# A change to a kernel

A Trainium2 kernel in raw Bass. Each change is traced through the code before it is run; then its result is given, and at the end why.

## The inputs

From the reference program:

~~~python
D_MODEL = 1024
BATCH = 1
SEQ = 256
DEPTH = 2
HG_HEADS = 4
HG_DK = 128
HG_DV = 128
HG_F = HG_HEADS * HG_DK
HG_V = HG_HEADS * HG_DV
HG_CHUNK = 64
SB_HEADS = 8
SB_DH = 64
SB_W = SB_HEADS * SB_DH
SB_BLOCK = 128
PEER_HEADS = 8
PEER_NKEYS = 128
PEER_N = PEER_NKEYS * PEER_NKEYS
PEER_DKEY = 128
PEER_TOPK = 16
PEER_TOK_BLOCK = 16
DN_ALPHA = (2.0 * DEPTH) ** 0.25
DN_BETA = (8.0 * DEPTH) ** -0.25
LN_EPS = 1e-5
RMS_EPS = 1e-6
IN_SIZES = (HG_F, HG_F, HG_V, HG_V, SB_W, SB_W, SB_W, D_MODEL, D_MODEL)
IN_WIDTH = sum(IN_SIZES)
IN_SPLITS = tuple(int(s) for s in np.cumsum(IN_SIZES)[:-1])
GRID_W = 64
CTX_LEN = 256
N_MIXERS = 2
N_HEADS = 16
N_KV_HEADS = 4
HEAD_DIM = D_MODEL // N_HEADS
GROUP = N_HEADS // N_KV_HEADS
Q_DIM = N_HEADS * HEAD_DIM
KV_DIM = N_KV_HEADS * HEAD_DIM
WINDOW = 128
BLOCK = 128
ROPE_THETA = 10000.0
ROPE_QUARTER = HEAD_DIM // 4
CONV_WIDTH = 3
D_FF = 2816
N_MOD = 9
NEG_INF = -1e30
HALF_STEP = 0.5
_drawn_inputs = setup_inputs
def setup_inputs(seed=0):
    out = dict(first_inputs(seed))
    for name, value in second_inputs(seed + 1).items():
        if name != "x":
            out[name + "_2"] = value
    return out
def setup_inputs(seed=0):
    import zlib
    import numpy as np
    out = dict(_drawn_inputs(seed))
    spreads = {}
    factors = {'b_ada': 4.563, 'lb_logits': 8.0, 'hg_norm_g': 32.316, 'attn_sink_2': 8.0}
    for name, (base, spread) in spreads.items():
        noise = np.random.default_rng([zlib.crc32(name.encode()), seed]).standard_normal(out[name].shape)
        drawn = base * np.exp(spread * noise) if base else spread * noise
        out[name] = jnp.asarray(drawn.astype(out[name].dtype))
    for name, factor in factors.items():
        out[name] = (out[name] * factor).astype(out[name].dtype)
    return out
~~~

## The kernel

This version passes the check below. Parts that the changes do not touch are left out, as marked.

~~~python
import math
from contextlib import ExitStack
import numpy as np
import concourse.bass as bass
from concourse import mybir
F32 = mybir.dt.float32
U32 = mybir.dt.uint32
F32R = mybir.dt.float32r
ALU = mybir.AluOpType
ACT = mybir.ActivationFunctionType
AX_X = mybir.AxisListType.X
P = 128
D = 1024
KC = D // P
SEQ = 256
# ... lines 16 to 21 left out
SB_HEADS = 8
SB_DH = 64
PEER_HEADS = 8
TOPK = 16
# ... lines 26 to 36 left out
ADA_FIRST = 4
BESIDE_MIXERS = (12, 10)
MOD_BESIDE = 2
LEVELS = (64, 32, 16, 8, 4, 2, 1)
STRIP = 32
# ... lines 42 to 44 left out
V_BMOD = 0
# ... lines 46 to 51 left out
        self.sem = sem
        self.base = 0
    def at(self, k):
        return self.base + k
class Steps:
    def __init__(self, eng, count):
        self.eng, self.count, self.n = eng, count, count.base
    def tick(self, ins):
        ins.then_inc(self.count.sem, 1)
        self.n += 1
        self.count.base = self.n
    def wait(self):
        self.eng.wait_ge(self.count.sem, self.n)
    def link(self, ins):
        self.tick(ins)
        self.wait()
    def loop(self, turns, per_turn, body):
        start = self.n
        with self.eng.Fori(0, turns) as i:
            self.n = start + i * per_turn
            body(i)
        self.n = self.count.base = start + turns * per_turn
# ... lines 74 to 112 left out
        self.order, self.landed_before, self.tiles = order, landed_before, 0
class WeightStream:
    SLOTS = 4
    def __init__(self, raw, hi, lo, whole, landed, hi_made, lo_made, used, whole_used):
        self.raw, self.hi, self.lo, self.whole = raw, hi, lo, whole
# ... lines 118 to 124 left out
        self.issued = 0
    def add(self, name, n, chunks, cols, source, split=True, last=None, deep=False):
# ... lines 127 to 152 left out
    def group(self, after=0):
        at = self.now + after
        return self.groups[at] if 0 <= at < len(self.groups) else None
    def split_before(self, g):
        return sum(o.n for o in self.groups if o.split and o.first < g.first)
    def whole_before(self, g):
        return sum(o.n for o in self.groups if not o.split and o.first < g.first)
# ... lines 160 to 171 left out
        at = g.starts(t, 2 * half)
# ... lines 173 to 176 left out
    def load(self, sp, g, t, j, turn):
        depth = len(g.run.order)
        slot, _ = g.place(t, j, turn)
        for half in range(2):
# ... lines 181 to 187 left out
            dst = self.part(g, t, slot, half, c0, c1).rearrange("p (c n) -> p c n", n=g.cols)
            sp.dma_start(dst, g.source(t, c0, c1)).then_inc(self.landed[2 * slot + half], 32)
# ... lines 190 to 216 left out
        self.issued = 2
# ... lines 218 to 224 left out
    def split_hi(self, act, tile, quarters=range(QUARTERS)):
# ... lines 226 to 228 left out
        before = self.groups[self.groups.index(g) - 1]
# ... lines 230 to 280 left out
        unit, at = 2 * t + c0 // 4, c0 % 4
# ... lines 282 to 287 left out
def _build(nc, ctx, a, out):
# ... lines 289 to 309 left out
    before = sb("before", [P, P])
    before_neg = sb("before_neg", [P, P])
# ... lines 312 to 325 left out
    ps = ctx.enter_context(nc.psum_tensor("ps", [P, 4, 1024], F32))
# ... lines 327 to 330 left out
    def begin_parts(name, size, dt=F32R, side_size=0):
# ... lines 332 to 334 left out
        if side_size:
            side = inner.enter_context(nc.sbuf_tensor(f"side_{name}", [P, side_size], F32))
# ... lines 337 to 347 left out
        at, out_ = 0, []
# ... lines 349 to 364 left out
    vec_step = signal("vec_step")
    act_step = signal("act_step")
# ... lines 367 to 384 left out
    turned = signal("turned")
# ... lines 386 to 389 left out
    sb_lost = signal("stick_losses_made")
    sb_summed = signal("stick_losses_summed")
    sb_left = signal("stick_rest_made")
    sb_weighed = signal("stick_weights_made")
    sb_valued = signal("stick_values_summed")
    sb_kept = signal("stick_values_kept")
# ... lines 396 to 406 left out
    summed = signal("summed")
# ... lines 408 to 443 left out
    mod_rows = signal("mod_rows")
# ... lines 445 to 483 left out
        at = MOD_BESIDE * l
# ... lines 485 to 535 left out
    with nc.Block(no_gpsimd_drain=True) as block:
# ... lines 537 to 541 left out
        def _(dve):
            dve.wait_ge(act_step.sem, act_step.base)
# ... lines 544 to 561 left out
    def project_features(pe, t, bank, x_parts, j=None, turn=None, arrive=None):
# ... lines 563 to 634 left out
    def ada_modulation(l):
        n = ADA_FIRST
        dst, bias = adacol[:, l, :], vcol[:, 0, V_BADA + 48 * l:V_BADA + 48 * (l + 1)]
# ... lines 638 to 640 left out
        with nc.Block(no_gpsimd_drain=True) as block:
            @block.sync
            def _(sp):
                weights.feed(sp)
                for dst, src in ((tri, "k_tri"), (before, "k_before"), (before_neg, "k_before_neg"),
                                 (level_mask, "k_levels")):
                    sp.dma_start(dst[:], a[src]).then_inc(late_loaded.sem, 16)
# ... lines 648 to 685 left out
            def _(dve):
                def tile(t, j, turn):
                    if j == 1:
                        for back in (1, 0):
# ... lines 690 to 692 left out
                            dve.tensor_tensor(dst[:, at], ps[:, 1 - back, 512:516], bias[:, at],
# ... lines 694 to 699 left out
    def first_features(scale, shift, full):
        def register(block):
            split_first = weights.first_tile(weights.group())
            @block.scalar
            def _(act):
                act.wait_ge(cols_ready.sem, cols_ready.at(1))
                act.wait_ge(pe_done.sem, pe_done.at(1))
                for pair in range(KC // 2):
                    for c in (2 * pair, 2 * pair + 1):
                        ins = act.activation(full[:, c, :],
                                             ps[:, 2 + c // 4, c % 4 * SEQ:(c % 4 + 1) * SEQ],
                                             ACT.Identity, bias=shift(c), scale=scol[:, c:c + 1])
# ... lines 712 to 715 left out
            def _(dve):
                v = Steps(dve, vec_step)
                dve.tensor_scalar(scol[:], scale, 1.0, None, ALU.add).then_inc(cols_ready.sem, 1)
                weights.split_lo(dve, split_first, (0,))
                for pair in range(KC // 2):
# ... lines 721 to 723 left out
                    dve.tensor_tensor(hT_lo[:, at, :], full[:, at, :], hT_hi[:, at, :].bitcast(F32),
                                      ALU.subtract).then_inc(pair_split.sem, 1)
# ... lines 726 to 741 left out
    def context_norm(scale, shift, gain, full, experts, heads):
        normed = y_tok
        with nc.Block(no_gpsimd_drain=True) as block:
# ... lines 745 to 754 left out
            def _(act):
                s_ = Steps(act, act_step)
                for t in range(TT):
                    s_.link(act.activation(normed[:, t, :], z_tok[:, t, :], ACT.Square,
                                           accum_out=stat[:, t:t + 1]))
                act.activation(stat[:, 2:4], stat[:, 0:2], ACT.Sqrt, bias=eps[:], scale=1.0 / D) \
                   .then_inc(act_ready.sem, 1)
                act.wait_ge(vec_ready.sem, vec_ready.at(1))
                for t in range(TT):
                    act.activation(normed[:, t, :], z_tok[:, t, :], ACT.Copy,
                                   scale=stat[:, 4 + t:5 + t]).then_inc(act_ready.sem, 1)
                act.wait_ge(cols_ready.sem, cols_ready.at(1))
                for t in range(TT):
                    act.wait_ge(pe_done.sem, pe_done.at(t + 1))
                    for c in range(KC):
                        act.activation(full[:, c, t * P:(t + 1) * P], ps[:, t, c * P:(c + 1) * P],
                                       ACT.Identity, bias=shift(c), scale=scol[:, c:c + 1])
            @block.vector
            def _(dve):
                dve.scalar_tensor_tensor(out=scol[:], in0=scale, scalar=1.0, in1=gain,
# ... lines 775 to 786 left out
    def broadcast_row(pe, column, unit):
        for c in range(KC):
            mm = pe.matmul(ps[:, unit, c * P:(c + 1) * P], column(c).to_broadcast([P, P]), ident[:],
                           start=True, stop=True)
        return mm
    def input_projection(l, qa, sg, km, ia, ga, qb, kb, vb, B, cleared, beside_columns, entry):
# ... lines 793 to 796 left out
        with nc.Block(no_gpsimd_drain=True) as block:
# ... lines 798 to 812 left out
            def _(act):
                for t in range(n):
                    split_ahead(act=act, tile=(t, t % 2, t // 2))
                    if t == 1:
                        product_wait(act, t)
                        act.activation(sg.rearrange("p h t -> p (h t)"), ps[:, t % 2, :], ACT.Sigmoid)
                        act.activation(km.rearrange("p h t -> p (h t)"), ps[:, t % 2, :],
                                       ACT.Sigmoid, scale=-1.0).then_inc(unit_free[t % 2].sem, 1)
                    elif t == 3:
# ... lines 822 to 825 left out
                    elif t == 5:
# ... lines 827 to 830 left out
            def _(dve):
# ... lines 832 to 840 left out
                if l:
                    renew(dve, Steps(dve, vec_step), 1)
                for t in range(n):
                    split_ahead(dve=dve, tile=(t, t % 2, t // 2))
                    if t == 0:
                        for ap in cleared:
                            dve.memset(ap, 0.0)
                        beside_columns(dve, Steps(dve, vec_step))
# ... lines 849 to 866 left out
                    else:
                        dst = flat.get(t, tokens.get(t)).rearrange("p h t -> p (h t)")
                        dve.tensor_copy(dst, ps[:, t % 2, :]).then_inc(unit_free[t % 2].sem, 1)
        forget_scaled.base += 1
        forget_logged.base += 1
        act_ready.base += 1
        units_used(n)
        weights.end()
    class StickBreaking:
        GROUPS = SB_HEADS // 2
        WIDTH = SEQ + P
        def __init__(self, qb, kb, vb, obT, Y, L, S):
            self.qb, self.kb, self.vb, self.obT = qb, kb, vb, obT
# ... lines 880 to 888 stand in the diff
                    at = slice(64 * n, 64 * n + 64)
                    mm = pe.matmul(self.bank[n][:, cols], self.kb[at, g, keys], self.qb[at, g, queries],
                                   start=True, stop=True)
            mm.then_inc(sb_scored.sem, 1)
        def sums(self, pe, g):
            pe.wait_ge(sb_lost.sem, sb_lost.at(g + 1))
            for n in range(2):
                u, L = self.bank[n], self.L
                pe.matmul(u[:, 0:SEQ], tri[:], L[:, n, 0:SEQ], start=True, stop=False)
                pe.matmul(u[:, P:SEQ], ones[:], L[:, n, SEQ:], start=False, stop=True)
                mm = pe.matmul(u[:, SEQ:], tri[:], L[:, n, SEQ:], start=True, stop=True)
# ... lines 900 to 919 stand in the diff
            act.wait_ge(sb_left.sem, sb_left.at(g + 1))
            act.activation(self.S, self.S, ACT.Exp).then_inc(sb_weighed.sem, 1)
        def losses(self, dve, v, g):
            L = self.L
# ... lines 924 to 950 stand in the diff
        def keep_gate(act, t):
# ... lines 952 to 959 stand in the diff
            def _(sp):
# ... lines 961 to 981 stand in the diff
                    for b in range(blocks):
                        mm = pe.matmul(ps[:, (n + 1) % 2, b * P:(b + 1) * P],
# ... lines 984 to 999 stand in the diff
                        b = h * TT + t
                        dst = ps[:, 1, t * 512 + h * P:t * 512 + (h + 1) * P]
                        mm = pe.matmul(dst, scores[:, b * P:(b + 1) * P], ia[:, t, h * P:(h + 1) * P],
                                       start=True, stop=(t == 0))
                        if t == 1:
                            mm = pe.matmul(dst, cross[:, h * P:(h + 1) * P],
                                           ia[:, 0, h * P:(h + 1) * P], start=False, stop=True)
                mm.then_inc(pe_done.sem, 1)
                stick.values(pe, NL // 2)
            def between(pe, pair):
                if pair == 2:
                    pe.wait_ge(vec_ready.sem, vec_ready.at(4 + NL))
                    for h in range(HG_HEADS):
                        for t in range(TT):
                            mm = pe.transpose(ps[:, 0, h * SEQ + t * P:h * SEQ + (t + 1) * P],
# ... lines 1015 to 1028 stand in the diff
                act.activation(stat[:, 8:16], stat[:, 0:8], ACT.Sqrt).then_inc(act_ready.sem, 1)
                beside.keep_rows(act)
            @block.vector
            def _(dve):
                v = Steps(dve, vec_step)
                q_all = qa.rearrange("p h t -> p (h t)")
                k_all = km.rearrange("p h t -> p (h t)")
                def take(n):
                    dve.wait_ge(pe_done.sem, pe_done.at(n + 1))
                    mask = level_mask[:, n, :].unsqueeze(1).to_broadcast([P, blocks, P])
                    v.link(dve.copy_predicated(
                        scores.rearrange("p (b t) -> p b t", t=P), mask,
                        ps[:, n % 2, :].rearrange("p (b t) -> p b t", t=P)))
                for n, m in enumerate(LEVELS):
                    nb = 1024 // (2 * m)
                    def halves(ap):
                        r = ap.rearrange("p (b two m) -> p b two m", two=2, m=m)
                        return r[:, :, 0, :], r[:, :, 1, :]
                    b_lo, b_hi = halves(B)
                    e_lo, e_hi = halves(E)
                    mid = b_lo[:, :, m - 1:m].to_broadcast([P, nb, m])
# ... lines 1050 to 1060 stand in the diff
                        dve.wait_ge(pe_done.sem, pe_done.at(n + 1))
                    v.link(dve.tensor_tensor(halves(qe)[1], halves(q_all)[1], e_hi, ALU.mult))
                    dve.tensor_tensor(halves(ke)[0], halves(k_all)[0], e_lo, ALU.mult) \
                       .then_inc(vec_ready.sem, 1)
                    dve.wait_ge(vec_ready.sem, vec_ready.at(1 + n))
                    if n % 2:
                        stick.rest(dve, v, n // 2)
                tiles = [ap.rearrange("p (h t m) -> p h t m", t=TT, m=P) for ap in (B, E, qe, ke, q_all, k_all)]
                tb, te, tq, tk, tqa, tka = tiles
# ... lines 1070 to 1077 stand in the diff
                dve.tensor_tensor(tk[:, :, 0, :], tka[:, :, 0, :], te[:, :, 0, :], ALU.mult) \
                   .then_inc(vec_ready.sem, 1)
                take(NL)
                stick.rest(dve, v, NL // 2)
                dve.wait_ge(pe_done.sem, pe_done.at(NL + 2))
                dve.tensor_copy(cross[:], ps[:, 0, 0:512]).then_inc(vec_ready.sem, 1)
                dve.wait_ge(pe_done.sem, pe_done.at(NL + 3))
                o_flat = o.rearrange("p t n -> p (t n)")
                dve.tensor_copy(o_flat, ps[:, 1, :]).then_inc(outputs_kept.sem, 1)
                dve.wait_ge(outputs_kept.sem, outputs_kept.at(1))
# ... lines 1088 to 1093 left out
                dve.wait_ge(act_ready.sem, act_ready.at(2 + NL))
                v.link(dve.reciprocal(stat[:, 16:24], stat[:, 8:16]))
                o_heads = o_flat.rearrange("p (b e) -> p b e", e=P)
                dve.tensor_tensor(o_heads, o_heads,
                                  stat[:, 16:24].unsqueeze(2).to_broadcast([P, 8, P]), ALU.mult) \
                   .then_inc(vec_ready.sem, 1)
                stick.keep(dve, v, NL // 2)
                dve.wait_ge(pe_done.sem, pe_done.at(4 + NL))
                for part in range(2):
                    for h in range(HG_HEADS):
                        gain = vcol[:, 3, V_HGG + 4 * l + h:V_HGG + 4 * l + h + 1]
                        src = ps[:, 0, h * SEQ:(h + 1) * SEQ]
                        if part == 0:
                            v.tick(dve.tensor_scalar(oaT[0][:, h, :], src, gain, None, ALU.mult))
                        else:
                            dve.scalar_tensor_tensor(
                                out=oaT[1][:, h, :], in0=src, scalar=gain,
                                in1=oaT[0][:, h, :].bitcast(F32), op0=ALU.mult, op1=ALU.subtract) \
                               .then_inc(outputs_split.sem, 1)
                    if part == 0:
                        v.wait()
                weights.split_lo(dve, ahead)
                beside.add_biases(dve, v)
# ... lines 1117 to 1152 left out
        cols_ready.base += 1 + NL
        vec_ready.base += 4 + NL
        act_ready.base += 2 + NL
        pe_done.base += 4 + NL
        stick.end()
        beside.end_phase()
    def residual_norm(dve, act_, v, pieces, gate, gain, shift):
# ... lines 1160 to 1175 left out
        for t in range(TT):
            v.link(dve.tensor_scalar(x_tok[:, t, :], x_tok[:, t, :], stat[:, 2 * t:2 * t + 1],
                                     stat[:, 8 + t:9 + t], ALU.subtract, ALU.mult))
            v.link(dve.tensor_tensor(x_tok[:, t, :], x_tok[:, t, :], gain, ALU.mult))
            v.tick(dve.tensor_tensor(x_tok[:, t, :], x_tok[:, t, :], shift, ALU.add))
    def load_rows(sp, l, k):
        sp.dma_start(rows[:, 1, :], a["ln_g"][l, k:k + 1, :].to_broadcast([P, D])) \
          .then_inc(loaded.sem, 16)
        sp.dma_start(rows[:, 2, :], a["ln_b"][l, k:k + 1, :].to_broadcast([P, D])) \
          .then_inc(loaded.sem, 16)
    def merge(block, l, oaT, obT, gates):
# ... lines 1187 to 1212 left out
        def _(dve):
            v = Steps(dve, vec_step)
            def split(pair):
                at = slice(2 * pair, 2 * pair + 2)
                dve.wait_ge(merged_rounded.sem, merged_rounded.at(pair + 1))
                dve.tensor_tensor(hT_lo[:, at, :], own[:, at, :], hT_hi[:, at, :].bitcast(F32),
                                  ALU.subtract).then_inc(merged_split.sem, 1)
# ... lines 1220 to 1247 left out
    def output_projection(block, l, ready, scale, shift, full):
# ... lines 1249 to 1276 left out
        def _(act):
# ... lines 1278 to 1286 left out
            for pair in range(KC // 2):
                act.wait_ge(pair_turned.sem, pair_turned.at(pair + 1))
                for c in (2 * pair, 2 * pair + 1):
                    ins = act.activation(full[:, c, :],
                                         ps[:, 2 + c // 4, c % 4 * SEQ:(c % 4 + 1) * SEQ],
                                         ACT.Identity, bias=bcol[:, c:c + 1],
                                         scale=scol[:, c:c + 1])
                ins.then_inc(pair_modulated.sem, 1)
        @block.vector
        def _(dve):
            v = Steps(dve, vec_step)
            def residual(t, k):
# ... lines 1299 to 1305 left out
                v.tick(dve.bn_stats(stat[:, at:at + 6], x_tok[:, t, cols]))
            split_ahead(dve=dve, tile=(0, 0, 0))
            v.tick(dve.scalar_tensor_tensor(out=bcol[:], in0=scale, scalar=1.0, in1=offset,
                                            op0=ALU.add, op1=ALU.mult))
            v.link(dve.scalar_tensor_tensor(out=scol[:], in0=scale, scalar=1.0, in1=gain,
# ... lines 1311 to 1315 left out
            for t in range(TT):
# ... lines 1317 to 1321 left out
                v.wait()
# ... lines 1323 to 1328 left out
                for part in range(1 + t):
                    n = D // (1 + t)
                    cols = slice(part * n, (part + 1) * n)
                    dve.tensor_scalar(normed[:, t, cols], x_tok[:, t, cols],
                                      stat[:, 2 * t:2 * t + 1], stat[:, 8 + t:9 + t],
                                      ALU.subtract, ALU.mult).then_inc(x_normed.sem, 1)
            for pair in range(KC // 2):
# ... lines 1336 to 1338 left out
                dve.tensor_tensor(hT_lo[:, at, :], full[:, at, :], hT_hi[:, at, :].bitcast(F32),
                                  ALU.subtract).then_inc(pair_split.sem, 1)
# ... lines 1341 to 1365 left out
    def peer_queries(block, l, hf_tok, pqT, keys, keysT, sc, arrive):
# ... lines 1367 to 1421 left out
        def _(dve):
            v = Steps(dve, vec_step)
# ... lines 1424 to 1427 left out
                v.link(dve.tensor_tensor(hf_tok[:, t, :], y_tok[:, t, :], rows[:, 0, :], ALU.mult))
                v.link(dve.tensor_tensor(hf_tok[:, t, :], hf_tok[:, t, :], rows[:, 1, :], ALU.add))
        keys_loaded.base += 32
        pe_done.base += 6
        act_ready.base += 4
        weights.end()
    class SideModulation:
        HOME = STRIP - 3
        def __init__(self, conditions, targets):
            self.conditions, self.targets = conditions, targets
# ... lines 1438 to 1444 stand in the diff
            v.tick(dve.tensor_copy(self.wide[:, :, self.HOME:self.HOME + self.conditions],
                                   cond[:, :, 0:self.conditions]))
        def halves(self, pe, first, last):
            for n in range(first, min(last, 2 * self.tiles)):
                t, half = n // 2, n % 2
                if half == 0:
                    self.sections = weights.sections(pe, t, t % 2, t // 2)
                start, chunks, (part,) = next(self.sections)
                at = self.HOME - self.conditions * t
                mm = strip_products(pe, 3, start, part, chunks, self.wide[:, :, at:at + STRIP], t == 0)
                weights.section_done(mm)
        def keep_rows(self, act):
            product_wait(act, self.tiles - 1)
            act.copy(self.row, ps[:, 3, 0:512]).then_inc(mod_rows.sem, 1)
        def turn_rows(self, pe):
            pe.wait_ge(mod_rows.sem, mod_rows.at(1))
            for b in range(4):
                mm = pe.matmul(self.turned[:, b, :], self.row[:, b * P:(b + 1) * P], strip_sum[:],
                               start=True, stop=True)
            mm.then_inc(mod_turned.sem, 1)
        def add_biases(self, dve, v):
            dve.wait_ge(mod_turned.sem, mod_turned.at(1))
            first = 0
            for n, kind, dst, bias in self.targets:
                k = dst.shape[2]
                for t in range(n):
                    at = self.conditions * (first + t) + kind
                    cols = slice(4 * t, 4 * t + 4)
                    v.tick(dve.tensor_tensor(dst[:, cols, :], self.turned[:, :, at:at + k],
                                             bias[:, cols].unsqueeze(2).to_broadcast([P, 4, k]),
# ... lines 1475 to 1516 left out
    def peer_select(l, sc, best, bestf, cand, pos, p12, eq, sel, steps, bend, index, gate, experts,
                    heads):
        tall = eq[:, 0, 0:PEER_HEADS * TOPK].rearrange("p (h k) -> p h k", k=TOPK)
        def top16_pair(dve, v, one, other):
            def both(step):
                for each in (one, other):
                    v.tick(step(*each))
            def both_after(step):
                for each in (one, other):
                    dve.wait_ge(vec_step.sem, v.n - 1)
                    v.tick(step(*each))
            both(lambda values, idx, scores: dve.max(values[:, 0:8], scores))
            both_after(lambda values, idx, scores: dve.max_index(idx[:, 0:8], values[:, 0:8], scores))
            both_after(lambda values, idx, scores: dve.match_replace(scores, values[:, 0:8], scores,
                                                                    -3.0e38))
            both_after(lambda values, idx, scores: dve.max(values[:, 8:16], scores))
            both_after(lambda values, idx, scores: dve.max_index(idx[:, 8:16], values[:, 8:16],
                                                                scores))
        weights.begin(f"mod{l}")
        pairs = weights.group().n // 2
        tiles, mod_tensor, mod_scalar = modulation_programs(
            l, rows[:, 0, :].rearrange("k (u n) -> k u n", u=2))
        with nc.Block(no_gpsimd_drain=True) as block:
# ... lines 1540 to 1558 left out
            def _(dve):
                v = Steps(dve, vec_step)
# ... lines 1561 to 1567 left out
                for t in range(TT):
# ... lines 1569 to 1574 left out
                    v.wait()
                    v.link(dve.tensor_copy(bestf, pos))
                    b = best.rearrange("p (h two) k -> p h two k", two=2)
                    v.tick(dve.tensor_tensor(
                        cand[:, :, 0:TOPK],
                        b[:, :, 0, 0:1].to_broadcast([P, PEER_HEADS, TOPK]), b[:, :, 1, :], ALU.add))
                    below = [P, PEER_HEADS, TOPK - 1, 8]
                    v.link(dve.tensor_tensor(
                        cand[:, :, TOPK:CANDS].rearrange("p h (i j) -> p h i j", j=8),
                        b[:, :, 0, 1:TOPK].unsqueeze(3).to_broadcast(below),
                        b[:, :, 1, 0:8].unsqueeze(2).to_broadcast(below), ALU.add))
# ... lines 1586 to 1590 left out
                    v.wait()
# ... lines 1592 to 1603 left out
                    v.link(dve.scalar_tensor_tensor(
                        out=steps, in0=bestf, scalar=1.0 / 256,
                        in1=iota16[:].unsqueeze(1).to_broadcast([P, 2 * PEER_HEADS, TOPK]),
# ... lines 1607 to 1613 left out
                    for k in range(2):
                        v.link(dve.tensor_tensor(e4, sel[:, k].unsqueeze(3).to_broadcast(shape),
                                                 st[:, :, k, :].unsqueeze(2).to_broadcast(shape),
# ... lines 1617 to 1630 left out
                    m = stat[:, 0:8].unsqueeze(2).to_broadcast([P, PEER_HEADS, TOPK])
                    dve.tensor_tensor(top, top, m, ALU.subtract).then_inc(vec_ready.sem, 1)
# ... lines 1633 to 1637 left out
                for u in range(2):
                    dve.wait_ge(unit_free[u].sem, unit_free[u].at(1 + tiles // 2))
                dst, bias = modcol[:, l, 72 - 4 * tiles:], vcol[:, 1 + l, V_BMOD + 72 - 4 * tiles:V_BMOD + 72]
# ... lines 1641 to 1656 left out
    class Experts:
# ... lines 1658 to 1716 left out
        def use(self, dve, head, first, last, turn=0):
# ... lines 1718 to 1749 left out
        def shared_cells(self, act, q, turn, side):
# ... lines 1751 to 1756 left out
            for r in range(SHARED):
                k = r * SHARE + SHARED_AT
                act.activation(self.diagonals[:, side, r, :], ident[:], ACT.Copy,
                               scale=self.cells[:, side, k:k + 1]).then_inc(diagonal_made.sem, 1)
        def shared_rows(self, pe, q, turn, side, opens):
            t, before = q // PEER_HEADS % TT, self.tensor_before(q * TOPK)
            for r in range(SHARED):
                k = r * SHARE + SHARED_AT
                pe.wait_ge(diagonal_made.sem, turn * SHARED + diagonal_made.at(before + r + 1))
# ... lines 1766 to 1817 left out
    def close_layer(l, experts):
# ... lines 1819 to 1834 left out
        if last:
            scale, shift = mod_cols(0, 1, 0), lambda c: modcol[:, 0, c, 0:1]
        else:
            scale, shift = adacol[:, 1, 8:16], lambda c: bcol[:, c:c + 1]
        with nc.Block(no_gpsimd_drain=True) as block:
# ... lines 1840 to 1844 left out
            def _(pe):
# ... lines 1846 to 1852 left out
                for q in range(late, HEADS):
                    experts.shared_rows(pe, q, 0, (q - late) % 2,
                                        q == max(experts.helped, HEADS - PEER_HEADS))
                    if q == turned_at:
# ... lines 1857 to 1859 left out
                        mm.then_inc(turned.sem, 1)
# ... lines 1861 to 1875 left out
            def _(act):
                s_ = Steps(act, act_step)
# ... lines 1878 to 1881 left out
                def root_of_squares(t):
# ... lines 1883 to 1886 left out
                    act.activation(stat[:, 42 + t:43 + t], stat[:, 40 + t:41 + t], ACT.Sqrt,
                                   bias=eps[:], scale=1.0 / D).then_inc(x_rooted.sem, 1)
# ... lines 1889 to 1903 left out
                for q in range(late, HEADS):
# ... lines 1905 to 1912 left out
                    if q == turned_at + 2:
                        act.wait_ge(cols_ready.sem, cols_ready.at(1))
                        act.wait_ge(turned.sem, turned.at(1))
                        for c in range(KC):
                            s_.tick(modulate(0, c))
                        s_.wait()
# ... lines 1919 to 1931 left out
            def _(dve):
# ... lines 1933 to 1952 left out
                def variance(t):
# ... lines 1954 to 1956 left out
                    v.wait()
# ... lines 1958 to 2103 left out
    def token_gate_up(block, name, hff, silu, prod, entry):
# ... lines 2105 to 2128 left out
        def _(dve):
            v = Steps(dve, vec_step)
            start = v.n
            def tile(t, j, turn):
# ... lines 2133 to 2140 left out
                dve.tensor_tensor(hff[1][:, at], prod[:, j, :], hff[0][:, at].bitcast(F32),
                                  ALU.subtract).then_inc(hidden_made.sem, 1)
# ... lines 2143 to 2154 left out
    def token_norm(parts_y, scale, shift, gain, full, gate):
        normed = y_tok
        def register(block):
# ... lines 2158 to 2180 left out
            def _(act):
# ... lines 2182 to 2184 left out
                s_ = Steps(act, act_step)
                for t in range(TT):
# ... lines 2187 to 2190 left out
                    act.activation(stat[:, 10 + t:11 + t], stat[:, 8 + t:9 + t], ACT.Sqrt,
                                   bias=eps[:], scale=1.0 / D).then_inc(x_rooted.sem, 1)
# ... lines 2193 to 2203 left out
            def _(dve):
# ... lines 2205 to 2221 left out
                for pair in range(KC // 2):
# ... lines 2223 to 2225 left out
                    dve.tensor_tensor(hT_lo[:, at, :], full[:, at, :], hT_hi[:, at, :].bitcast(F32),
                                      ALU.subtract).then_inc(pair_split.sem, 1)
# ... lines 2228 to 2481 left out
        at = V_NG + (l * 6 + k) * KC
# ... lines 2483 to 2511 left out
        at = V_CW + k * KC + c
        return vcol[:, 3, at:at + 1]
    def conv_projection(h, b_gate, u, up, experts, heads):
        weights.begin("conv_z")
        with nc.Block(no_gpsimd_drain=True) as block:
# ... lines 2517 to 2526 left out
            def _(act):
                for t in range(4):
                    product_wait(act, t)
                    dst = b_gate[:, 4 * t:4 * t + 4, :] if t < 2 else u[:, 4 * (t - 2):4 * (t - 1), :]
# ... lines 2531 to 2550 left out
    def conv_taps(b_gate, up, h, experts, heads):
# ... lines 2552 to 2554 left out
        with nc.Block(no_gpsimd_drain=True) as block:
            fetching(block, experts, heads)
            @block.scalar
            def _(act):
                for c in range(KC):
                    for k in range(3):
                        ins = act.activation(diagonals[:, 3 * c + k, :], ident[:], ACT.Copy,
                                             scale=conv_tap(k, c))
# ... lines 2563 to 2588 left out
    def token_conv(block, b_gate, u, up, y, yT, entry):
# ... lines 2590 to 2633 left out
        def _(dve):
# ... lines 2635 to 2640 left out
            def mix(n):
                at = pieces[n]
                dve.wait_ge(conv_tapped.sem, conv_tapped.at(n + 1))
                for k in (1, 2):
# ... lines 2645 to 2648 left out
                    v.wait()
                dve.tensor_tensor(y[:, at, :], y[:, at, :], b_gate[:, at, :], ALU.mult) \
                   .then_inc(conv_mixed.sem, 1)
            def split(n):
                at = pieces[n]
                dve.wait_ge(conv_rounded.sem, conv_rounded.at(n + 1))
                dve.tensor_tensor(yT[1][:, at, :], y[:, at, :], yT[0][:, at, :].bitcast(F32),
                                  ALU.subtract).then_inc(conv_split.sem, 1 if n else 2)
# ... lines 2657 to 2667 left out
            v.wait()
# ... lines 2669 to 2708 left out
    def rotate(dve, v, t, heads, out_, src, cos, sin, tmp, halves=(0, 1)):
# ... lines 2710 to 2759 left out
    def copy_keys(dve, v, dst, head0, src):
# ... lines 2761 to 2767 left out
        v.wait()
    def queries_and_keys(block, qk, rot, vx, qkT, cos, sin, tmp, band, sink, entry):
# ... lines 2770 to 2789 left out
        def _(sp):
# ... lines 2791 to 2793 left out
            sp.dma_start(sink, a["attn_sink_2"].to_broadcast([P, NQ])).then_inc(loaded.sem, 16)
# ... lines 2795 to 2855 left out
    def window_attention(block, qkT, rot, rotate_late, kzT, vx, vz, s, pT, band, sink, less_sink):
# ... lines 2857 to 2860 left out
        def _(pe):
            def scores(k):
                i, t = divmod(k, 2)
                if k >= 2:
                    pe.wait_ge(expd.sem, expd.at(k - 1))
                if k == 8:
                    pe.wait_ge(heads_copied.sem, heads_copied.at(TT))
                kv = i // 2
                bank = [ps[:, t, e * 512:(e + 1) * 512] for e in range(2)]
                half = [slice(64 * e, 64 * e + 64) for e in range(2)]
                chunk = [kv // 2 + (0 if e == kv % 2 else 2) for e in range(2)]
                q = [qkT[half[e], i, t * P:(t + 1) * P] for e in range(2)]
                for e in range(2):
                    pe.matmul(bank[e][:, 256:512], q[e], kzT[half[e], chunk[e], :],
                              start=True, stop=True)
                for e in range(2):
                    pe.matmul(bank[e][:, 0:256], q[e], qkT[half[e], 8 + chunk[e], :],
                              start=True, stop=False, skip_group_check=True)
                at = (1 - t) * P
                for e in range(2):
                    mm = pe.matmul(bank[e][:, at:at + P], ident[:], band[:, t, :],
                                   start=False, stop=True, skip_group_check=True)
                mm.then_inc(scored.sem, 1)
            def turn(k):
                for e in range(2):
# ... lines 2886 to 2891 left out
                    mm.then_inc(turned.sem, 1)
            def values(k):
                i, t = divmod(k, 2)
                pe.wait_ge(copied.sem, copied.at(2 * k + 2))
                if k in (8, 12):
                    pe.wait_ge(cols_ready.sem, cols_ready.at(k // 4 - 1))
                if k == 4:
                    pe.wait_ge(heads_copied.sem, heads_copied.at(TT))
                kv = i // 2
                at = i % 4 * SEQ + t * P
                for c in range(4):
                    v = (vx if c < 2 else vz)[:, c % 2, kv * HD:(kv + 1) * HD]
                    for e in range(2):
                        mm = pe.matmul(ps[64 * e:64 * e + 64, 3, at:at + P], v, pT[:, k % 2, e, c, :],
                                       start=(c == 0), stop=(c == 3), skip_group_check=True)
                mm.then_inc(summed.sem, 1)
# ... lines 2908 to 2927 left out
        def _(act):
            def copy_turned(k):
                for e in range(2):
                    act.wait_ge(turned.sem, turned.at(2 * k + e + 1))
# ... lines 2932 to 2957 left out
        def _(dve):
# ... lines 2959 to 2979 left out
            def keep_sums(k):
                dve.wait_ge(summed.sem, summed.at(k + 1))
                pair = k // 4
                hi, lo = [o[:, 2 * pair:2 * pair + 2, :].rearrange("p c t -> p (c t)") for o in hT]
# ... lines 2984 to 3016 left out
    for l in range(DEPTH):
# ... lines 3018 to 3025 left out
        ke, scores, cross = work[:, 0:1024], work[:, 1024:2048], work[:, 2048:2560]
        at = 4 * ADA_FIRST
        own = (12 - ADA_FIRST, 0, adacol[:, l, at:48].unsqueeze(2),
               vcol[:, 0, V_BADA + 48 * l + at:V_BADA + 48 * (l + 1)])
        if l == 0:
            beside = SideModulation(1, [own, (ADA_FIRST, 0, adacol[:, 1, 0:at].unsqueeze(2),
                                              vcol[:, 0, V_BADA + 48:V_BADA + 48 + at])])
        else:
            beside = SideModulation(3, [own, (MOD_BESIDE, 1, modcol[:, 1, 0:4 * MOD_BESIDE],
# ... lines 3035 to 3042 left out
        Y, L, S = [ap[:, 0:2 * StickBreaking.WIDTH].rearrange("p (n w) -> p n w", n=2)
# ... lines 3044 to 3089 left out
    scores, qk, rot, vx, qkT, cos, sin, tmp, band, sink, less_sink, pT = carve(
# ... lines 3091 to 3143 left out
    def put(g, at, name, part=slice(None)):
# ... lines 3145 to 3183 left out
~~~

## The check

Each version is built for the chip and then run in the instruction-level simulator with its race detector on. The run must end, and the outputs must be finite and agree with the reference within bounds. A version can fail by a data race, a semaphore race, a deadlock, NaN or inf, wrong values, a read of memory that it has not written, or a refusal by the build. The simulator fills memory that was never written with NaN and refuses most reads of bytes that still belong to an earlier tile.

## Change 1, to the kernel above

~~~diff
--- before.py
+++ after.py
@@ -880,9 +880,12 @@
             self.Y, self.L, self.S = Y, L, S
             self.bank = [ps[:, 2, n * 512:n * 512 + self.WIDTH] for n in range(2)]
             self.banks = ps[:, 2, :].rearrange("p (h n) -> p h n", h=2)[:, :, 0:self.WIDTH]
+            self.summed = ps[:, 3, 512:512 + SEQ]
+        def edges(self, ap):
+            return ap.rearrange("p h (k s) -> p h k s", s=P)[:, :, 0:3:2, :]
         def scores(self, pe, g):
             if g:
-                pe.wait_ge(sb_kept.sem, sb_kept.at(g))
+                pe.wait_ge(sb_left.sem, sb_left.at(g))
             for keys, queries, cols in ((slice(0, P), slice(0, SEQ), slice(0, SEQ)),
                                         (slice(P, SEQ), slice(P, SEQ), slice(SEQ, self.WIDTH))):
                 for n in range(2):
@@ -900,20 +903,23 @@
             mm.then_inc(sb_summed.sem, 1)
         def values(self, pe, g):
             pe.wait_ge(sb_weighed.sem, sb_weighed.at(g + 1))
+            if g:
+                pe.wait_ge(sb_kept.sem, sb_kept.at(g))
             for n in range(2):
                 h = 2 * g + n
-                dst = ps[64 * n:64 * n + 64, 2, 0:SEQ]
+                dst = self.summed[64 * n:64 * n + 64, :]
                 pe.matmul(dst, self.vb[:, 0, h * 64:(h + 1) * 64], self.S[:, n, 0:SEQ],
                           start=True, stop=False, skip_group_check=True)
                 mm = pe.matmul(dst[:, P:SEQ], self.vb[:, 1, h * 64:(h + 1) * 64], self.S[:, n, SEQ:],
                                start=False, stop=True, skip_group_check=True)
             mm.then_inc(sb_valued.sem, 1)
-        def logs(self, act, g):
+        def sizes(self, act, s_, g):
             scale = 1.0 / math.sqrt(SB_DH)
-            s_ = Steps(act, act_step)
             act.wait_ge(sb_scored.sem, sb_scored.at(g + 1))
             act.activation(self.Y, self.banks, ACT.Copy, scale=scale)
-            s_.link(act.activation(self.L, self.banks, ACT.Abs, scale=scale))
+            s_.tick(act.activation(self.L, self.banks, ACT.Abs, scale=scale))
+        def logs(self, act, s_):
+            s_.wait()
             s_.link(act.activation(self.L, self.L, ACT.Exp, scale=-1.0))
             act.activation(self.L, self.L, ACT.Ln, bias=1.0).then_inc(sb_logged.sem, 1)
         def weights(self, act, g):
@@ -924,27 +930,26 @@
             dve.wait_ge(sb_logged.sem, sb_logged.at(g + 1))
             v.link(dve.scalar_tensor_tensor(out=L, in0=self.Y, scalar=0.0, in1=L,
                                             op0=ALU.max, op1=ALU.add))
-            mask = before[:].unsqueeze(1).to_broadcast([P, 2, P])
-            v.link(dve.tensor_tensor(L[:, :, 0:P], L[:, :, 0:P], mask, ALU.mult))
-            dve.tensor_tensor(L[:, :, SEQ:], L[:, :, SEQ:], mask, ALU.mult).then_inc(sb_lost.sem, 1)
+            mask = before[:].unsqueeze(1).unsqueeze(1).to_broadcast([P, 2, 2, P])
+            dve.tensor_tensor(self.edges(L), self.edges(L), mask, ALU.mult).then_inc(sb_lost.sem, 1)
         def rest(self, dve, v, g):
             S = self.S
             dve.wait_ge(sb_summed.sem, sb_summed.at(g + 1))
             v.link(dve.tensor_tensor(S, self.Y, self.banks, ALU.subtract))
-            neg = before_neg[:].unsqueeze(1).to_broadcast([P, 2, P])
-            v.link(dve.tensor_tensor(S[:, :, 0:P], S[:, :, 0:P], neg, ALU.add))
-            dve.tensor_tensor(S[:, :, SEQ:], S[:, :, SEQ:], neg, ALU.add).then_inc(sb_left.sem, 1)
+            neg = before_neg[:].unsqueeze(1).unsqueeze(1).to_broadcast([P, 2, 2, P])
+            dve.tensor_tensor(self.edges(S), self.edges(S), neg, ALU.add).then_inc(sb_left.sem, 1)
         def keep(self, dve, v, g):
             dve.wait_ge(sb_valued.sem, sb_valued.at(g + 1))
             hi, lo = [o[:, g, :] for o in self.obT]
-            v.link(dve.tensor_copy(hi, ps[:, 2, 0:SEQ]))
-            dve.tensor_tensor(lo, ps[:, 2, 0:SEQ], hi.bitcast(F32), ALU.subtract) \
+            v.link(dve.tensor_copy(hi, self.summed))
+            dve.tensor_tensor(lo, self.summed, hi.bitcast(F32), ALU.subtract) \
                .then_inc(sb_kept.sem, 1)
         def end(self):
             for signal_ in (sb_scored, sb_logged, sb_lost, sb_summed, sb_left, sb_weighed, sb_valued,
                             sb_kept):
                 signal_.base += self.GROUPS
-    BESIDE_LEVELS = ((2, 3, 3, 3, 3, 3, 3, 2, 2), (2, 2, 3, 2, 3, 2, 3, 2, 1))
+    BESIDE_VALUES = ((2, 3, 3, 3), (2, 3, 3, 3))
+    BESIDE_LEVELS = ((2, 1, 2, 1, 2, 1, 2, 2), (2, 1, 1, 1, 1, 0, 1, 2))
     def mixers(l, qa, sg, km, ia, ga, oaT, tmp, beside, stick, gates):
         B, E, qe, ke, scores, cross, o, sq = tmp
         blocks = HG_HEADS * TT
@@ -952,8 +957,7 @@
             g = gates[:, t * 4:(t + 1) * 4, :].rearrange("p b t -> p (b t)")
             act.activation(g, ps[:, (t + 1) % 2, :], ACT.Sigmoid).then_inc(unit_free[(t + 1) % 2].sem, 1)
         NL = len(LEVELS)
-        turns = [sum(BESIDE_LEVELS[l][:n]) for n in range(NL + 3)]
-        assert turns[-1] == 2 * beside.tiles
+        assert sum(BESIDE_VALUES[l]) + sum(BESIDE_LEVELS[l]) == 2 * beside.tiles
         ahead = weights.first_tile(weights.named(f"gates{l}"))
         with nc.Block(no_gpsimd_drain=True) as block:
             @block.sync
@@ -961,21 +965,25 @@
                 beside.feed(sp)
             @block.tensor
             def _(pe):
+                issued = [0]
+                def fill(n):
+                    beside.halves(pe, issued[0], issued[0] + n)
+                    issued[0] += n
                 def stick_step(n):
                     g = n // 2
-                    if n % 2 == 0:
-                        if g:
-                            stick.scores(pe, g)
-                    else:
+                    if n % 2:
                         stick.sums(pe, g)
+                        return
+                    stick.scores(pe, g)
+                    if g:
+                        stick.values(pe, g - 1)
+                    fill(BESIDE_VALUES[l][g])
                 for h in range(HG_HEADS):
                     for t in range(TT):
                         b = h * TT + t
                         mm = pe.matmul(ps[:, 0, b * P:(b + 1) * P], km[:, h, t * P:(t + 1) * P],
                                        qa[:, h, t * P:(t + 1) * P], start=True, stop=True)
                 mm.then_inc(pe_done.sem, 1)
-                stick.scores(pe, 0)
-                beside.halves(pe, 0, turns[1])
                 for n in range(NL):
                     stick_step(n)
                     pe.wait_ge(vec_ready.sem, vec_ready.at(1 + n))
@@ -984,16 +992,14 @@
                                        ke[:, b * P:(b + 1) * P], qe[:, b * P:(b + 1) * P],
                                        start=True, stop=True)
                     mm.then_inc(pe_done.sem, 1)
-                    beside.halves(pe, turns[n + 1], turns[n + 2])
-                    if n % 2:
-                        stick.values(pe, n // 2)
+                    fill(BESIDE_LEVELS[l][n])
                 stick_step(NL)
                 pe.wait_ge(vec_ready.sem, vec_ready.at(1 + NL))
                 for h in range(HG_HEADS):
                     mm = pe.matmul(ps[:, 0, h * P:(h + 1) * P], ke[:, 2 * h * P:(2 * h + 1) * P],
                                    qe[:, (2 * h + 1) * P:(2 * h + 2) * P], start=True, stop=True)
                 mm.then_inc(pe_done.sem, 1)
-                beside.halves(pe, turns[NL + 1], turns[NL + 2])
+                fill(BESIDE_LEVELS[l][NL])
                 pe.wait_ge(vec_ready.sem, vec_ready.at(2 + NL))
                 for t in range(TT):
                     for h in range(HG_HEADS):
@@ -1015,14 +1021,18 @@
                                               o[:, t, h * P:(h + 1) * P], ident[:])
                     mm.then_inc(pe_done.sem, 1)
                 if pair == 3:
+                    pe.wait_ge(sb_kept.sem, sb_kept.at(stick.GROUPS))
                     beside.turn_rows(pe)
             @block.scalar
             def _(act):
+                s_ = Steps(act, act_step)
                 for n in range(NL + 1):
+                    if n % 2 == 0:
+                        stick.sizes(act, s_, n // 2)
                     act.wait_ge(cols_ready.sem, cols_ready.at(1 + n))
                     act.activation(E[:], E[:], ACT.Exp).then_inc(act_ready.sem, 1)
                     if n % 2 == 0:
-                        stick.logs(act, n // 2)
+                        stick.logs(act, s_)
                     else:
                         stick.weights(act, n // 2)
                 act.wait_ge(vec_ready.sem, vec_ready.at(3 + NL))
@@ -1050,11 +1060,11 @@
                     v.tick(dve.tensor_tensor(e_hi, b_hi, mid, ALU.subtract))
                     v.wait()
                     dve.tensor_tensor(e_lo, mid, b_lo, ALU.subtract).then_inc(cols_ready.sem, 1)
+                    if n % 2:
+                        stick.losses(dve, v, n // 2)
                     if n >= 1:
                         take(n - 1)
-                    if n % 2:
-                        stick.losses(dve, v, n // 2)
-                    elif n:
+                    if n and n % 2 == 0:
                         stick.keep(dve, v, n // 2 - 1)
                     dve.wait_ge(act_ready.sem, act_ready.at(1 + n))
                     if n >= 1:
@@ -1070,8 +1080,8 @@
                 v.link(dve.tensor_copy(te[:, :, 1, :], tb[:, :, 1, :]))
                 dve.tensor_tensor(te[:, :, 0, :], tb[:, :, 0, P - 1:P].to_broadcast([P, HG_HEADS, P]),
                                   tb[:, :, 0, :], ALU.subtract).then_inc(cols_ready.sem, 1)
+                stick.losses(dve, v, NL // 2)
                 take(NL - 1)
-                stick.losses(dve, v, NL // 2)
                 dve.wait_ge(act_ready.sem, act_ready.at(1 + NL))
                 dve.wait_ge(pe_done.sem, pe_done.at(NL + 1))
                 v.link(dve.tensor_tensor(tq[:, :, 1, :], tqa[:, :, 1, :], te[:, :, 1, :], ALU.mult))
@@ -1438,7 +1448,7 @@
             self.tiles = sum(n for n, _, _, _ in targets)
             self.wide = side[:, 0:2 * STRIP * KC].rearrange("p (c n) -> p c n", c=KC)
             self.row = side[:, 2 * STRIP * KC:2 * STRIP * KC + 512]
-            self.turned = ps[:, 3, 512:512 + 4 * STRIP].rearrange("p (b n) -> p b n", n=STRIP)
+            self.turned = ps[:, 3, 512 + SEQ:512 + SEQ + 4 * STRIP].rearrange("p (b n) -> p b n", n=STRIP)
             assert self.tiles * conditions <= STRIP
         def spread(self, dve, v):
             v.link(dve.memset(self.wide, 0.0))
~~~

### Trace

1. The diff, hunk by hunk.
 - Class head: `self.summed = ps[:, 3, 512:768]`; `edges` views an AP as `p h k s` with k in {0, 2}; `scores` waits `sb_left.at(g)` instead of `sb_kept.at(g)`.
 - `values`: waits `sb_kept.at(g)`, writes `self.summed`. `logs` becomes `sizes` plus `logs`, with a shared `s_`.
 - `losses` and `rest`: two masked edge operations become one. `keep` reads `self.summed`. `BESIDE_VALUES` and `BESIDE_LEVELS` are new tables.
 - PE program: `fill` replaces `turns`; `values(g-1)` moves to after `scores(g)`.
 - `between`: a wait on `sb_kept.at(GROUPS)` before `turn_rows`.
 - ACT: `sizes` goes ahead of the `cols_ready` wait. DVE: `losses` goes ahead of `take`.
 - `turned` moves to columns 768..895 of unit 3.

2. Banks. `ps` is `[P, 4, 1024]` fp32, so a unit is two 2 KiB banks. The scores and sums stay in unit 2, banks 4 and 5 (384 of 512 columns each). `summed` is columns 512..767 of unit 3, in bank 7. `turned` is 768..895, also in bank 7 and below 1024. The strip products and `keep_rows` use `ps[:, 3, 0:512]`, bank 6. No output crosses a bank.

3. Is an open accumulation group cleared in bank 7? `values` opens with `start=True` on 64 partitions (two quadrants), then adds into `dst[:, P:SEQ]` with `start=False`; n=0 and n=1 use separate quadrants. The Trainium skill's PSUM page says a starting matmul clears bits over its bank and written quadrants. `fill` starts only in bank 6, and no other start in bank 7 falls between the two matmuls of an n. `turn_rows` comes after the last `values` in PE order. The sums stay correct.

4. Does PE write bank 7 while DVE reads it? `keep(g)` waits `sb_valued.at(g+1)`, links the `hi` copy, and raises `sb_kept` on the `lo` subtract. `values(g)` for g>=1 waits `sb_kept.at(g)`: values(1) needs keep(0), values(3) needs keep(2). `turn_rows` waits `sb_kept.at(4)`, so keep(3) has finished reading. `add_biases` waits `mod_turned`. The new neighbour in the bank is ordered on both sides.

5. Does `scores(g)` overwrite unit 2 too early under the weaker wait? The readers of group g-1 are ACT in `sizes` and DVE in `rest`. `rest` links `S = Y - banks` before the edge operation that raises `sb_left`. The ACT reads precede `sb_logged`, then `sb_lost`, then `sums(g-1)`, which is earlier on PE. Values no longer live in unit 2, so `sb_kept` is not needed there.

6. Buffers reused earlier.
 - Y: `sizes(g)` waits `sb_scored.at(g+1)`, raised after PE waited `sb_left.at(g)`; the DVE read of Y in `rest(g-1)` is finished.
 - L: PE reads it in `sums(g-1)`, before `scores(g)`. MATMULs complete in program order, and `rest(g-1)` also waited `sb_summed`. Closed.
 - S: `rest(g)` writes S while `values(g-1)` might read it. On DVE, `keep(g-1)` sits at n=2g and waits `sb_valued.at(g)`; `rest(g)` is at n=2g+1. For g=3, keep(2) is at n=6 and rest(3) follows `take(7)`. Closed.
 - ACT's Exp of S in group g-1 precedes `sb_weighed`, hence `values(g-1)`. Closed.

7. ACT chain. `sizes` issues the Copy to Y, then ticks the Abs to L. The Exp of E lies between, then `s_.wait()` and the linked Exp of L. `s_.n` is the tick of Abs, and no printed line ticks `act_step` between. The Copy of Y is earlier on ACT's strict FIFO than the Ln that raises `sb_logged`. Could sizes(0), now ahead of `cols_ready.at(1)`, race a DVE write of Y or L? The printed DVE lines before that signal make E only; the carving of Y, L and S is partly left out.

8. Operands. L is `[P, 2, 384]`; `edges` gives `[P, 2, 2, 128]` with steps 384, 256, 1, covering columns 0..127 and 256..383, the same two ranges the old operations masked. The mask broadcasts to `[P, 2, 2, P]`. That is three free dimensions, the form `cand[:, :, TOPK:CANDS]` already uses in `tensor_tensor`. The in-place operands coincide exactly. The two old ranges are disjoint, so the dropped link between them protected nothing; the link on the producing operation remains.

9. Table counts. Layer 0 values 2+3+3+3=11, levels 2+1+2+1+2+1+2+2=13, total 24 against 12 tiles. Layer 1 is 11 + 9 = 20 against 8+2=10 tiles. Indices: `stick_step` runs n=0..7, so even n give g=0..3 for `BESIDE_VALUES`; levels use 0..6 and NL=7, eight entries. The fills run in order and `self.sections` persists across odd cuts.

10. Deadlock, first trips. PE issues scores(0). ACT runs sizes(0), then Exp after cols_ready 1, then logs raises sb_logged 1. DVE n=1: cols_ready 2, losses(0) gives sb_lost 1, take(0) with pe_done 1, act_ready 2 from ACT n=1, pe_done 2 from PE level 0, vec_ready 2, then rest(0) waits sb_summed 1. PE reaches sums(0) after level 0 and needs only sb_lost 1. sb_left 1 lets ACT run weights(0) and PE run scores(1). ACT n=2 sizes(1) gets sb_scored 2; values(0) gets sb_weighed 1. DVE n=2: cols_ready 3, take(1), keep(0) on sb_valued 1. No wait points backwards.

11. Middle and end. DVE n=5: losses(2) waits sb_logged 3, made at ACT n=4 from scores(2), which needs sb_left 2 from n=3; rest(2) then gives sb_left 3. At n=6 scores(3) passes on it and sizes(3) follows; keep(2) needs values(2), which follows scores(3) on PE and needs weights(2) from ACT n=5. After the loop, cols_ready 8 precedes losses(3), which needs sb_logged 4 from ACT n=6. sums(3) needs sb_lost 4; pe_done 7 and 8 come from levels 5 and 6, ahead of sums(3). rest(3) gives sb_left 4, weights(3) gives sb_weighed 4, and values(3) also needs sb_kept 3, already raised at n=6.

12. Tail. keep(3) waits only sb_valued 4, which PE raises before `between`. PE's pair 2 waits vec_ready 11, which DVE raises before keep(3); pair 3 waits sb_kept 4. DVE then waits pe_done 11 from pair 2. No cycle forms. `end` advances all eight signals by 4, matching four increments each.

13. `take(n-1)` still links before `vec_ready.at(n+1)`, so the score banks in units 0 and 1 keep their ordering after `losses` moved ahead. The `losses` and `take` operations touch L and `scores` respectively.

14. Weighing: no printed step leaves a fault. The riskiest new access is the shared use of bank 7 by values, `keep` and `turn_rows`; it is closed by `pe.wait_ge(sb_kept.sem, sb_kept.at(stick.GROUPS))` and the `sb_kept` wait in `values`. The residue is the unseen carving of Y and L. The forecast is a pass.

Verdict before the run: it passes the check (chance of passing: 90 in 100).

### Result

The version passed the check. It also gave the right result on a Trainium2 chip.

## Why change 1 passed

A near version failed with a data race:

~~~text
PsumBankConflict: PSUM bank conflict (core 0): PE WRITE(ps) and the earlier DVE READ(ps) both use PSUM bank 7, partitions 0-31, and nothing orders them: the earlier instruction is DVE instruction #157 and engine PE is only synchronized with DVE instructions through #155.
Prior Instruction I-1664 : DVE TensorTensor wait:S[vec_step]>=51 out=[dt.float32r@parts_layer0_set+3840:[[4096, 128], [1, 256]]] in=[dt.float32@ps_set+3584:[[4096, 128], [1, 256]], dt.float32@parts_layer0_set+2816:[[4096, 128], [1, 256]]] op=AluOpType.subtract  update:S[stick_values_kept]++1
[cut]
~~~

From that version to this one:

~~~diff
--- before.py
+++ after.py
@@ -1022,4 +1022,5 @@
                     mm.then_inc(pe_done.sem, 1)
                 if pair == 3:
+                    pe.wait_ge(sb_kept.sem, sb_kept.at(stick.GROUPS))
                     beside.turn_rows(pe)
             @block.scalar
~~~

The easiest place to break is PSUM bank 7. `self.summed` now sits at `ps[:, 3, 512:512 + SEQ]` and `self.turned` at columns 768 to 895 of the same unit: disjoint columns, one 2 KiB bank. In the kernel before the change `keep` read `ps[:, 2, 0:SEQ]`, so `turn_rows` shared no bank with `keep`.

The last `keep` waits only for `sb_valued`. DVE issues it after the multiply that raises `vec_ready` to 11, and PE's `pair == 2` waits for just that 11. PE therefore learns nothing of the two reads in `keep`. The added `pe.wait_ge(sb_kept.sem, sb_kept.at(stick.GROUPS))` waits for the fourth `sb_kept`, which the later of these reads, the `lo` subtract, raises.

The near version lacks only this line. Its message names a DVE subtract reading `ps_set+3584`, which is 3·1024+512, with `update:S[stick_values_kept]++1`: the `lo` subtract. PE was synchronized only through #155, likely the `vec_ready` multiply, two before #157. The PE write is cut off; it is likely a `turn_rows` matmul.

The deciding rule is in the message and in the Trainium skill's PSUM page: two engines in one bank and quadrant need an order even at disjoint columns. That page reports a hardware error for such a collision; no chip run of the near version is shown.

The trace in hindsight. The forecast was right. Step 4 decided it, together with step 2's bank count: `turn_rows` waits for `sb_kept.at(4)`, so the last `keep`'s reads of bank 7 are over. Step 12 adds that PE's earlier wait, `vec_ready` 11, is raised before that `keep`. Step 3 rests on `strip_products`, whose body is left out, for its claim that `fill` starts only in bank 6. Step 7 left the carving of Y and L open; the pass settles that for the simulator's check.

To carry over. When a change moves a PSUM buffer into a bank and quadrant that another engine's later work shares, check that the writer is ordered after the last read, for example by a wait on a signal that this read or a later compute instruction on the reader's engine raises, even where the columns are disjoint; a signal raised earlier on the reader's queue does not cover that read.
